# A change to a kernel

A Trainium2 kernel in raw Bass. Each change is traced through the code before it is run; then its result is given, and at the end why.

## The inputs

From the reference program:

~~~python
D_MODEL = 1024
BATCH = 1
SEQ = 2048
DEPTH = 1
DEC_BATCH = 8
DEC_SEQ = 16
PAST_LEN = 128
CHUNK = 64
D_MIX = D_MODEL
D_A = D_MIX // 2
D_B = D_MIX - D_A
N_GROUPS_A = 4
GROUP_DIM_A = D_A // N_GROUPS_A
GMLP_CHUNK = 128
N_HEADS_B = 8
HEAD_DIM_B = D_B // N_HEADS_B
LEFT_CHUNKS = 8
BAND = (LEFT_CHUNKS + 1) * CHUNK
MAX_REL = 128
N_REL = 2 * MAX_REL + 1
D_IN = 3 * D_A + 4 * D_B
ALPHA = (2 * DEPTH) ** 0.25
BETA = (8 * DEPTH) ** -0.25
LN_EPS = 1e-5
kernel_name = "hybrid_gmlp_bandattn_stream_step"
_drawn_inputs = setup_inputs
def setup_inputs(seed: int = 0) -> dict:
    key = jax.random.key(seed)
    ks = jax.random.split(key, 13)
    kv_past = min(LEFT_CHUNKS * CHUNK, PAST_LEN)
    def nrm(k, shape):
        return jax.random.normal(k, shape, jnp.float32)
    return {
        'x_prompt': nrm(ks[0], (BATCH, SEQ, D_MODEL)),
        'x_sample': nrm(ks[1], (DEC_BATCH, DEC_SEQ, D_MODEL)),
        'cache_k': nrm(ks[2], (DEPTH, DEC_BATCH, kv_past, N_HEADS_B, HEAD_DIM_B)),
        'cache_v': nrm(ks[3], (DEPTH, DEC_BATCH, kv_past, N_HEADS_B, HEAD_DIM_B)),
        'w_in': nrm(ks[4], (DEPTH, D_MODEL, D_IN)) * (D_MODEL ** -0.5),
        'w_sgu': nrm(ks[5], (DEPTH, N_GROUPS_A, GMLP_CHUNK, GMLP_CHUNK)) * (GMLP_CHUNK ** -0.5),
        'b_sgu': 1.0 + 0.1 * nrm(ks[6], (DEPTH, N_GROUPS_A, GMLP_CHUNK)),
        'ln_v_g': 1.0 + 0.1 * nrm(ks[7], (DEPTH, D_A)),
        'ln_v_b': 0.02 * nrm(ks[8], (DEPTH, D_A)),
        'rel_bias': 0.2 * nrm(ks[9], (DEPTH, N_HEADS_B, N_REL)),
        'w_out': nrm(ks[10], (DEPTH, D_MIX, D_MODEL)) * (D_MIX ** -0.5 * BETA),
        'ln_g': 1.0 + 0.1 * nrm(ks[11], (DEPTH, D_MODEL)),
        'ln_b': 0.02 * nrm(ks[12], (DEPTH, D_MODEL)),
    }
def setup_inputs(seed=0):
    import zlib
    import numpy as np
    out = dict(_drawn_inputs(seed))
    spreads = {}
    factors = {'b_sgu': 4.051, 'ln_v_b': 2.957, 'rel_bias': 8.0, 'ln_b': 2.906}
    for name, (base, spread) in spreads.items():
        noise = np.random.default_rng([zlib.crc32(name.encode()), seed]).standard_normal(out[name].shape)
        drawn = base * np.exp(spread * noise) if base else spread * noise
        out[name] = __import__('jax').numpy.asarray(drawn.astype(out[name].dtype))
    for name, factor in factors.items():
        out[name] = (out[name] * factor).astype(out[name].dtype)
    return out
~~~

## The kernel

This version passes the check below. Parts that the changes do not touch are left out, as marked.

~~~python
import numpy as np
import concourse.bass as bass
from concourse import mybir
from contextlib import ExitStack
P = 128
D = 1024
KC = D // P
HK = KC // 2
SEQ = 2048
SB, SN = 8, 16
T = SEQ + SB * SN
TILES = T // P
PTILES = SEQ // P
GRP = 4
HD = 64
HEADS = 8
PAST = 128
SKEYS = PAST + SN
WIN = 640
CLIP = 128
REL = 6 * P
KEEP = 512
NEAR = 320
ALPHA = 2.0 ** 0.25
EPS = 1e-5
QSCALE = -(HD ** -0.5)
MASKED = 3.0e38
KR = 6
TAIL = 4
IDLE_PRODUCTS = 11
HALF_S = SB * SN // 2
# ... lines 32 to 34 left out
WIDTH = [512, 576]
# ... lines 36 to 39 left out
NP = len(PAIRS)
OPS = 7
ALL_PAIRS = PASSES * NP
SUM_OF = [0, 2, 0, 1, 0, 3, 2]
FINAL = [(0, 0), (1, 1), (1, 0), (0, 1)]
# ... lines 45 to 59 left out
def unit_of(n):
    pas, kind, g0 = pair_of(n // 4)
    dg, tb = FINAL[n % 4]
    return pas, kind, g0 + dg, tb
NUNITS = 4 * ALL_PAIRS
def counted(kinds):
    out = {}
    for n in range(NUNITS):
        if unit_of(n)[1] in kinds:
            out[n] = len(out) + 1
    return out
U_COUNT = counted(("u",))
ZA_COUNT = counted(("za",))
HANDED = counted(("z", "za", "q", "k"))
U_UNITS = list(U_COUNT)
def stores():
    place, count, turn = {}, [0] * 4, 0
    def staged(event, slots, each):
        place[event] = [(s, count[s]) for s in slots]
        for s in slots:
            count[s] += each
    for event in EVENTS:
        if event[0] == "va":
            staged(event, [2 + event[1] % 2], 2 if event[1] == TILES - 1 else 1)
        elif event[0] == "v":
            if event[1] in (0, V_MID):
                place["before", event[1]] = list(count)
            staged(event, [event[1] % 4 if event[1] >= V_MID else 2 + event[1] % 2], 1)
            turn = 0
        elif event[2] >= 3:
# ... lines 90 to 98 stand in the diff
    out, count = {}, [0, 0]
    for n in range(NUNITS):
        pas, kind, _, tb = unit_of(n)
        if pas and kind == "k":
            count[n % 2] += 1 + tb
            out[n] = count[n % 2]
    return out, count
KT_AFTER, KT_ALL = k_tail_stores()
def step_builds(step):
    m, p = divmod(step, OPS)
    pas = m // NP
    first, last = pas * NP * OPS, (pas + 1) * NP * OPS
    out = []
    if step - first in FIRST_IN:
        out += [("op", pas * NP, FIRST_IN[step - first])]
    b, p_b = divmod(step - LAG, OPS)
    if step - LAG >= first and b + 1 < (pas + 1) * NP:
        out.append(("op", b + 1, p_b))
    return out + [("piece", pas + 1, j) for j in PIECES_IN.get(last - step, ())]
# ... lines 118 to 124 left out
    for pas in range(PASSES):
# ... lines 126 to 176 left out
UNITS = [(t, p) for t in range(PTILES) for p in range(GRP)]
# ... lines 178 to 198 left out
def key_runs(t):
# ... lines 200 to 203 left out
    first = (t - 4) % KR
    n = 2 if KR - first in (1, 2) else 3
    return [(first, n, 512 - n * P), ((first + n) % KR, 5 - n, 512)]
def score_columns(t):
    return (key_runs(t)[0][2], 512 if t == 2 else key_tiles(t) * P)
def skewed(s_skew, heads, queries, past, keys):
    first = WIN - 1 - past
    flat = s_skew.rearrange("h i m -> h (i m)")[heads, first:first + queries * REL]
    return flat.rearrange("h (i m) -> i h m", m=REL)[:, :, 0:keys]
def hybrid_stream_step(nc, x, x_t, x_tiles, w_tok, w_pair, w_o, w_sgu, b_sgu, ln_v_g, ln_v_b, ln_v_cols, rel_rev, ln_g, ln_b,
                       cache_k, cache_v, y_out, v_all, k_tail, gv_out):
# ... lines 215 to 218 left out
    with ctx:
        def dram(name, shape, dt=f32):
            return nc.dram_tensor(name, shape, dt).ap()
# ... lines 222 to 229 stand in the diff
        s_skew = dram("s_skew", [HEADS, P, REL + 1])
        base = -(-nc.sbuf_base // 64) * 64
        def at(name, offset, shape, dt=f32):
            return nc.alloc_sbuf_tensor_at(name, [P, *shape], dt, offset=base + offset)
        x_slot = 8 * HK * WIDTH[1]
        xo_h = [[at(f"xo_h{a}_{p}", x_slot * X_SLOT[a][p], [HK, n], f32r) for p in range(OPS)] for a, n in enumerate(WIDTH)]
        xo_l = [[at(f"xo_l{a}_{p}", x_slot * X_SLOT[a][p] + 4 * HK * n, [HK, n], f32r) for p in range(OPS)]
                for a, n in enumerate(WIDTH)]
        xo_f = [[at(f"xo_f{a}_{p}", x_slot * X_SLOT[a][p] + 4 * HK * n, [HK, n]) for p in range(OPS)]
                for a, n in enumerate(WIDTH)]
        lnvg, lnvb, bs, wt, wts = (at(name, x_slot * j + 8 * HK * WIDTH[0], shape) for j, (name, shape) in enumerate((
            ("lnvg", [512]), ("lnvb", [512]), ("bs", [GRP, P]), ("wt", [GRP, P]), ("wts", [GRP, P]))))
        copy_at = 8 * HK * WIDTH[1] * OPS
        copies = [at(f"copy{j}", copy_at + 4 * WIDTH[1] * i, [WIDTH[1]]) for j, i in enumerate((1, 0, 2))]
# ... lines 244 to 256 left out
        st = [at(f"st{s}", st_at + 4 * WIDTH[1] * s, [WIDTH[1]]) for s in range(4)]
        mixb_at = st_at + 16 * WIDTH[1]
        mixb = [at(f"mixb{s}", mixb_at + 4 * WIDTH[1] * s, [WIDTH[1]]) for s in range(2)]
        rel = at("rel", mixb_at, [512])
        cs_at = mixb_at + 8 * WIDTH[1]
        cs = [at(f"cs{s}", cs_at + 4 * WIDTH[1] * s, [WIDTH[1]]) for s in range(2)]
# ... lines 263 to 265 left out
        xt_h = [at(f"xt_h{b}", a, [HK, P], f32r) for b, a in enumerate(xt_at)]
        xt_l = [at(f"xt_l{b}", a + 2048, [HK, P], f32r) for b, a in enumerate(xt_at)]
        xt_f = [at(f"xt_f{b}", a + 2048, [HK, P]) for b, a in enumerate(xt_at)]
        here = cs_at + 8 * WIDTH[1]
# ... lines 270 to 274 left out
        stats_v, mv_v, rstd_v = at("stats_v", here + 96, [6]), at("mv_v", here + 128, [2]), at("rstd_v", here + 160, [1])
        shift_v, spare = at("shift_v", here + 256, [1]), at("spare", here + 192, [1])
        v_cols = at("v_cols", here + 224, [2 * GRP])
# ... lines 278 to 285 stand in the diff
        low, den, rden = (at(name, x_at[1] + 32256 + 64 * j, [SLOTS + 1]) for j, name in enumerate(("low", "den", "rden")))
        stats_o = at("stats_o", x_at[1] + 32448, [12])
        mv = [at(f"mv_o{s}", x_at[1] + 32512 + 64 * s, [2]) for s in range(2)]
        rstd = [at(f"rstd_o{s}", x_at[1] + 32640 + 64 * s, [1]) for s in range(2)]
        shift = [at(f"shift{s}", x_at[1] + 32672 + 64 * s, [1]) for s in range(2)]
        v = [at(f"v{s}", a, [512])
             for s, a in enumerate((mixb_at, mixb_at + 2048, cs_at, cs_at + 2048, x_at[2] + 20480, u_at + 5632))]
        wo_h = [at("wo_h0", x_at[2], [KC, 512], f32r), at("wo_h1", x_at[4], [KC, 512], f32r)]
        z = [at(f"z{s}", x_at[2] + 16384 + 2048 * s, [GRP, P]) for s in range(2)]
        wo_l = [at("wo_l0", x_at[3], [KC, 512], f32r), at("wo_l1", ring_at, [KC, 512], f32r)]
        wo_raw = [at("wo_raw0", x_at[3], [KC, 512]), at("wo_raw1", ring_at, [KC, 512])]
        yh = [at(f"yh{s}", x_at[3 + s] + 16384, [KC, P], f32r) for s in range(2)]
        yl = [at(f"yl{s}", x_at[3 + s] + 20480, [KC, P], f32r) for s in range(2)]
        yr = [at(f"yr{s}", x_at[3 + s] + 20480, [KC, P]) for s in range(2)]
        r = [at(f"r{s}", ring_at + 16384 + 4096 * s, [D]) for s in range(2)]
        gain, offset = at("gain", ring_at + 24576, [D]), at("offset", ring_at + 28672, [D])
# ... lines 302 to 311 left out
        s_ps = [ctx.enter_context(nc.psum_tensor(f"s_ps{h}", [P, 1024], f32)) for h in range(2)]
        pt_both = ctx.enter_context(nc.psum_tensor("pt_ps", [P, 2, 8, HD], f32))
# ... lines 314 to 341 left out
        xt_loaded = [[sem(f"xt_loaded{b}_{h}") for h in range(2)] for b in range(3)]
# ... lines 343 to 363 left out
        handed = sem("handed")
        u_gelu = sem("u_gelu")
        finished = sem("finished")
        za_scaled = sem("za_scaled")
        st_stored = [sem(f"st_stored{s}") for s in range(4)]
# ... lines 369 to 373 left out
        vn_ready = sem("vn_ready")
        mix_done = sem("mix_done")
        mix_copied = sem("mix_copied")
        mixb_loaded = [sem(f"mixb_loaded{s}") for s in range(2)]
        u_mixed = sem("u_mixed")
        ya_full = sem("ya_full")
        kf_stored = [sem(f"kf_stored{s}") for s in range(2)]
        qk_loaded = [sem(f"qk_loaded{s}") for s in range(2)]
        v_loaded = [sem(f"v_loaded{s}") for s in range(2)]
        z_loaded = [sem(f"z_loaded{s}") for s in range(2)]
        y_loaded = [sem(f"y_loaded{s}") for s in range(2)]
        r_loaded = [sem(f"r_loaded{s}") for s in range(2)]
        bias_loaded = sem("bias_loaded")
# ... lines 387 to 392 left out
        scored = sem("scored")
# ... lines 394 to 427 left out
        s_turned = sem("s_turned")
        s_copied = sem("s_copied")
        s_weighed = sem("s_weighed")
# ... lines 431 to 437 stand in the diff
            return held[:, m % 2, 0:WIDTH[0]] if SPLIT[pas] == 1 else held[:, :, 0:WIDTH[pas] // 2]
        def wide(held, pas):
            held = held[:, 0:WIDTH[pas]]
            return held if SPLIT[pas] == 1 else held.rearrange("p (c j) -> p c j", c=2)
        def unit_sum(n):
            pas, kind, _, tb = unit_of(n)
            return u[FINAL[n % 4][0]][tb] if kind == "u" or pas and kind == "k" else cs[n % 2]
        def key_slots(rows, i, first, count):
# ... lines 446 to 452 stand in the diff
            return s_ps[0][:, 0:512] if V_CYCLES + half > NU // 2 and half % 2 else out_ps[:]
        def out_free(half):
            return half - 1 if V_CYCLES + half > NU // 2 else half
# ... lines 456 to 461 left out
        def _(sp):
# ... lines 463 to 471 left out
            def load_xo(kc):
                for p, at_k, tb in ((0, kc, 0), (4, kc, 1), (6, HK + kc, 1), (3, HK + kc, 0)):
                    t0 = BLOCK_AT[0][tb]
                    sp.dma_start(xo_f[0][p][:, kc, :], x_t[:, at_k, t0:t0 + WIDTH[0]]).then_inc(xo_loaded[kc], 16)
            def load_xb(p):
                j = (0, 4, 3, 6).index(p)
                t0 = BLOCK_AT[1][j % 2]
                sp.dma_start(xo_f[1][p][:], x_t[:, HK * (j // 2):HK * (j // 2) + HK, t0:t0 + WIDTH[1]]).then_inc(xb_loaded[j], 16)
            def store_mix(t):
                sp.wait_ge(mix_copied, t + 1)
                s = STAGED["va", t][0][0]
                held = st[s][:, 0:512].rearrange("p (g t) -> p g t", g=GRP)
                if t < PTILES:
                    t0 = t * P + (HALF_S if t >= 12 else 0)
                    sp.dma_start(s_mix[:, :, t0:t0 + P].rearrange("g c t -> c g t"), held).then_inc(st_stored[s], 16)
                else:
                    for tb in range(2):
                        t0 = BLOCK_AT[1][tb] + KEEP
                        sp.dma_start(s_mix[:, :, t0:t0 + HALF_S].rearrange("g c t -> c g t"),
                                     held[:, :, tb * HALF_S:(tb + 1) * HALF_S]).then_inc(st_stored[s], 16)
            def load_mixb(j):
                pas, _, g, tb = unit_of(U_UNITS[j])
                t0 = BLOCK_AT[pas][tb]
                sp.dma_start(mixb[j % 2][:, 0:WIDTH[pas]], s_mix[g, :, t0:t0 + WIDTH[pas]]).then_inc(mixb_loaded[j % 2], 16)
            def store_unit(n):
                pas, kind, g, tb = unit_of(n)
                if kind == "u":
                    return
# ... lines 500 to 511 stand in the diff
                    if pas and kind in ("z", "za"):
                        dst = (s_z if kind == "z" else s_y)[PTILES, :, g, tb * HALF_S:(tb + 1) * HALF_S]
                        sp.dma_start(dst, st[s][:, KEEP:WIDTH[1]]).then_inc(st_stored[s], 16)
                if n in KT_AFTER:
                    sp.dma_start(k_tail[g, :, KEEP + tb * HALF_S:KEEP + (tb + 1) * HALF_S],
                                 unit_sum(n)[:, KEEP:WIDTH[1]]).then_inc(kf_stored[n % 2], 16)
                    if tb:
                        sp.dma_start(k_tail[g, :, 0:KEEP], unit_sum(n)[:, 0:KEEP]).then_inc(kf_stored[n % 2], 16)
            def mixb_after(n):
                if n in U_COUNT:
                    j = U_COUNT[n] - 1
                    if j + 2 < len(U_UNITS) and j + 2 not in (8, 9):
                        sp.wait_ge(u_mixed, j + 1)
                        load_mixb(j + 2)
            def store_v(t):
                s = STAGED["v", t][0][0]
# ... lines 528 to 535 stand in the diff
                sp.dma_start(v[t % KR][:], v_all[t * P:t * P + P, :]).then_inc(v_loaded[t % 2], 16)
            def load_z(t):
                sp.dma_start(z[t % 2][:], s_z[t]).then_inc(z_loaded[t % 2], 16)
            def load_y(n):
# ... lines 540 to 562 left out
            for t in range(TILES):
# ... lines 564 to 585 left out
                if t == 13:
                    for last in (6, 7):
                        s, stored = STAGED["va", last][0]
                        sp.wait_ge(st_stored[s], 16 * (stored + 1))
# ... lines 590 to 592 left out
            for pas in range(PASSES):
                for m in range(NP * pas, NP * pas + NP):
                    for p in range(OPS):
# ... lines 596 to 613 left out
                            mixb_after(4 * m - 2 + p)
                        if m == NP - 1 and p in (3, 5, 6):
                            sp.wait_ge(proj_done, DONE["f", m, p - 1])
                            load_xb({3: 4, 5: 0, 6: 6}[p])
                        if m == ALL_PAIRS - 1 and p == 1:
                            sp.wait_ge(ya_full, len(ZA_COUNT))
                            sp.wait_ge(u_mixed, len(U_UNITS))
                            for s in range(2):
                                sp.wait_ge(kf_stored[s], 16 * KT_ALL[s])
                            for h in range(2):
                                load_xt("v", V_SPLIT, h)
                sp.wait_ge(added, 4 * NP * (pas + 1))
                store_unit(4 * NP * (pas + 1) - 1)
                if pas == 0:
                    for t in range(V_MID // 2):
                        store_v(t)
                    for last in (TILES - 2, TILES - 1):
                        s, stored = STAGED["va", last][0]
                        sp.wait_ge(st_stored[s], 16 * (stored + 1 + (last == TILES - 1)))
# ... lines 633 to 641 left out
            for s in range(4):
                sp.wait_ge(st_stored[s], 16 * STAGED["before", V_MID][s])
# ... lines 644 to 656 left out
            for cycle in range(CYCLES + 2):
                t = cycle // 2
                if cycle % 2 == 0 and 1 <= t < PTILES - 1:
                    sp.wait_ge(scored, 2 * GRP * t)
# ... lines 661 to 690 left out
                for b in at_cycle(cycle, 3):
                    if b < SB - 1:
                        sp.wait_ge(s_weighed, b + 1)
                        load_values(b + 1)
                if cycle % 2 == 1 and 1 <= t < PTILES - 1:
                    sp.wait_ge(weighed, GRP * t)
                    if t == 1:
                        for s in range(2):
                            sp.wait_ge(kf_stored[s], 16 * KT_ALL[s])
                    if t == 3:
                        sp.wait_ge(ya_full, len(ZA_COUNT))
                    load_v(t + 1)
                    sp.wait_ge(gated, t)
                    load_z(t + 1)
                for b in at_cycle(cycle, 0):
# ... lines 706 to 715 left out
                if cycle == V_CYCLES:
                    load_keys(0)
                    sp.wait_ge(st_stored[3], 16 * STORES[3])
                    sp.wait_ge(st_stored[0], 16 * STORES[0])
                    load_values(0)
                    for h in range(HEADS):
                        src = skewed(s_skew, slice(h, h + 1), SN, PAST, SKEYS)[:, 0, :]
                        sp.dma_start(sbias[h * SN:(h + 1) * SN, :], src).then_inc(sbias_loaded, 16)
                    sp.dma_start(zs[:], s_z[TILES - 1]).then_inc(zs_loaded, 16)
                    sp.dma_start(gain[:], ln_g.partition_broadcast(P)).then_inc(ln_loaded, 16)
                    sp.dma_start(offset[:], ln_b.partition_broadcast(P)).then_inc(ln_loaded, 16)
            for n in range(TILES - 2, TILES):
                for part in range(2):
                    at_d = slice(D // 2 * part, D // 2 * (part + 1))
                    sp.wait_ge(last_ready, 2 * (n - POOL_TILES) + part + 1)
                    sp.dma_start(y_out[n * P:n * P + P, at_d], r[n % 2][:, at_d]).then_inc(r_stored[n % 2], 16)
            for s in range(2):
                n_stores = sum(2 if n >= TILES - 2 else 1 for n in range(s, TILES, 2))
                sp.wait_ge(r_stored[s], 16 * n_stores)
            sp.wait_ge(gv_stored, 16)
            for s in range(2):
                sp.wait_ge(kf_stored[s], 16 * KT_ALL[s])
            for s in range(2):
                sp.wait_ge(st_stored[s], 16 * STORES[s])
                sp.wait_ge(st_stored[2 + s], 16 * STORES[2 + s])
        @block.gpsimd
        def _(pool):
# ... lines 743 to 750 left out
            def keep_past(m, held, need):
                pool.wait_ge(held, need)
# ... lines 753 to 755 left out
            def sum_x(j):
                p, kc = X_SUMS[0][j]
                out, first, second = {1: (1, 4, 0), 2: (2, 6, 1), 4: (4, 6, 4), 5: (5, 3, 2)}[p]
# ... lines 759 to 761 left out
                nc.gpsimd.tensor_tensor(xo_f[0][out][:, kc, :], xo_f[0][first][:, kc, :], xo_f[0][second][:, kc, :],
                                        ALU.subtract).then_inc(x_summed, 1)
            def sum_w(m, i):
# ... lines 765 to 777 left out
                if i == 1:
                    nc.gpsimd.tensor_tensor(s2[:], s1[:], a11[:], ALU.subtract).then_inc(w_summed, 1)
                if i == 2:
                    nc.gpsimd.tensor_tensor(a21[:], a11[:], a21[:], ALU.subtract).then_inc(w_summed, 1)
                if i == 3:
                    nc.gpsimd.tensor_tensor(s4[:], a12[:], s2[:], ALU.subtract).then_inc(w_summed, 1)
            def gate_u(n):
                if n not in U_COUNT:
                    return
                pas, _, _, tb = unit_of(n)
                j = U_COUNT[n] - 1
                held = unit_sum(n)[:, 0:WIDTH[pas]]
                pool.wait_ge(mixb_loaded[j % 2], 16 * (j // 2 + 1))
                pool.wait_ge(u_gelu, j + 1)
                nc.gpsimd.tensor_tensor(held, held, mixb[j % 2][:, 0:WIDTH[pas]], ALU.mult).then_inc(u_mixed, 1)
            for t in range(TILES):
# ... lines 794 to 800 left out
                nc.gpsimd.tensor_scalar(shift_v[:], mv_v[:, 0:1], rstd_v[:], -1.0,
                                        ALU.mult, ALU.mult).then_inc(shift_v_ready, 1)
# ... lines 803 to 808 left out
            for pas in range(PASSES):
                first = NP * pas
# ... lines 811 to 824 left out
            nc.gpsimd.memset(bias[HD:P, 0:HD], MASKED).then_inc(far_ready, 1)
# ... lines 826 to 834 left out
            for n in range(TILES):
# ... lines 836 to 839 left out
                if n < POOL_TILES:
                    pool.wait_ge(rstd_ready, n + 1)
                    nc.gpsimd.tensor_scalar(shift[n % 2][:], mv[n % 2][:, 0:1], rstd[n % 2][:], -1.0,
                                            ALU.mult, ALU.mult).then_inc(shifted, 1)
                    pool.wait_ge(centred, n + 1)
                    nc.gpsimd.tensor_tensor(r[n % 2][:], r[n % 2][:], gain[:], ALU.mult).then_inc(scaled, 1)
                    pool.wait_ge(scaled, n + 1)
                    nc.gpsimd.tensor_tensor(r[n % 2][:], r[n % 2][:], offset[:], ALU.add).then_inc(r_ready, 1)
        @block.scalar
        def _(act):
# ... lines 850 to 853 left out
            def w_high_part(what):
                if what[0] == "piece":
                    _, stage, j = what
                    act.wait_ge(piece_loaded[j], 16 * (stage + 1))
                    nc.scalar.activation(wp[:, j, 0, :], wp_raw[:, j, 1, :], ACT.Copy).then_inc(w_high, 1)
                    return
                _, m, p = what
# ... lines 861 to 870 left out
                nc.scalar.activation(wf[:, p, 0], operand[p][:], ACT.Copy).then_inc(w_high, 1)
            def xt_high_part(kind, t, h):
                b = xt_place(kind, t, h)
                act.wait_ge(xt_loaded[xt_signal(kind, t)][h], 16 * (xt_loads_before(kind, t) + 1))
                nc.scalar.activation(xt_h[b][:], xt_f[b][:], ACT.Copy).then_inc(xt_high, 1)
            def xo_high_part(a, kc, p):
# ... lines 877 to 885 left out
                nc.scalar.activation(xo_h[a][p][:, kc, :], xo_f[a][p][:, kc, :], ACT.Copy).then_inc(xo_high, 1)
            def copy_shared(i):
                act.wait_ge(q_part, i + 1)
                act.wait_ge(added, 4 * NP - (3, 1, 0, 0)[i])
                if i == 3:
                    act.wait_ge(finished, FINISHED[4 * NP - 2])
                nc.scalar.activation(shared[i][:, 0:512], v_ps[i], ACT.Copy).then_inc(q_copied, 1)
            def normalise_va(t):
                act.wait_ge(shift_v_ready, t + 1)
                nc.scalar.activation(st[t % 2][:, 0:512], st[t % 2][:, 0:512], ACT.Identity, bias=shift_v[:],
                                     scale=rstd_v[:]).then_inc(vn_ready, 1)
            def copy_sum(m, p):
# ... lines 898 to 905 left out
                nc.scalar.activation(wide(copies[p // 2], pas), sum_at(p, m), ACT.Copy).then_inc(copied, 1)
            def hand(n):
                pas, kind, g, tb = unit_of(n)
                held = unit_sum(n)[:, 0:WIDTH[pas]]
                act.wait_ge(added, n + 1)
                if kind == "u":
                    nc.scalar.activation(held, held, ACT.Gelu).then_inc(u_gelu, 1)
                    return
                s, stored = STAGED["unit", n][0]
                if stored:
                    act.wait_ge(st_stored[s], 16 * stored)
                out = st[s][:, 0:WIDTH[pas]]
                if kind in ("z", "za"):
                    nc.scalar.activation(out, held, ACT.Tanh, scale=0.5).then_inc(handed, 1)
                    return
                scale = QSCALE if kind == "q" else 1.0
# ... lines 922 to 928 stand in the diff
                act.wait_ge(st_stored[s], 16 * stored)
                nc.scalar.activation(st[s][:, 0:512], v_ps[t], ACT.Copy).then_inc(tile_evac, 1)
            for j in KO[:2]:
                load_piece(0, j)
            act.wait_ge(const_ready, 2)
            nc.scalar.activation(spare[:], eps[:], ACT.Copy)
# ... lines 935 to 946 left out
            for t in range(TILES):
# ... lines 948 to 958 left out
                nc.scalar.activation(st[t % 2][:, 0:512], tile_ps[t % 4], ACT.Gelu).then_inc(tile_evac, 1)
# ... lines 960 to 967 left out
            for pas in range(PASSES):
                first, last = NP * pas * OPS, NP * (pas + 1) * OPS
# ... lines 970 to 1034 left out
            def copy_turned(unit):
# ... lines 1036 to 1038 left out
                if n > 4:
                    act.wait_ge(turned, TURNED_BEFORE[unit] + 2)
                    for half in range(2):
                        held = pt[unit % 2][:, 8:10, HD * half:HD * half + HD]
                        nc.scalar.activation(held, fifth_ps[half].rearrange("p (g t) -> p g t", g=2), ACT.Copy).then_inc(pt_copied, 1)
# ... lines 1044 to 1047 left out
                held = pt[unit % 2][:, 0:m, :].rearrange("p g (h t) -> p h g t", h=2)
                nc.scalar.activation(held, pt_both[:, :, 0:m, :], ACT.Copy).then_inc(pt_copied, 1)
# ... lines 1050 to 1061 left out
            def place_stream(b):
# ... lines 1063 to 1067 left out
                nc.scalar.activation(kt[:, :, PAST:SKEYS], ks[:, :, at_b], ACT.Copy).then_inc(q_ready, 1)
                nc.scalar.activation(qd[0:HD, :, 0:SN], qs[0:HD, :, at_b], ACT.Copy).then_inc(q_ready, 1)
                nc.scalar.activation(qd[HD:P, :, SN:2 * SN], qs[HD:P, :, at_b], ACT.Copy).then_inc(q_ready, 1)
            def copy_stream(b):
                if b == 0:
                    act.wait_ge(st_stored[0], 16 * STORES[0])
# ... lines 1074 to 1076 left out
                nc.scalar.activation(pts[:, 0, :], s_ps[0][:, 0:P], ACT.Copy).then_inc(s_copied, 1)
                nc.scalar.activation(pts[0:SN, 1, :], s_ps[0][0:SN, P:2 * P], ACT.Copy).then_inc(s_copied, 1)
            def keep_sums(b):
# ... lines 1080 to 1082 left out
                nc.scalar.activation(so[:], o_ps[:, 0:P], ACT.Copy).then_inc(so_kept, 1)
            def y_high_part(n):
                act.wait_ge(y_loaded[n % 2], 16 * (n // 2 + 1))
                if n < PTILES:
                    act.wait_ge(gated, n + 1)
                    nc.scalar.activation(yh[n % 2][:], yr[n % 2][:], ACT.Copy).then_inc(y_high, 1)
                else:
                    act.wait_ge(ys_ready, 2 * SB)
                    nc.scalar.activation(yh[n % 2][:, GRP:KC, :], ysb[:], ACT.Copy)
                    nc.scalar.activation(yh[n % 2][:, 0:GRP, :], yr[n % 2][:, 0:GRP, :], ACT.Copy).then_inc(y_high, 1)
            def centre(n):
                act.wait_ge(shifted, n + 1)
                nc.scalar.activation(r[n % 2][:], r[n % 2][:], ACT.Identity, bias=shift[n % 2][:],
                                     scale=rstd[n % 2][:]).then_inc(centred, 1)
            def high_wo(j):
                h, k0 = j // 4, 2 * (j % 4)
                held = (slice(None), slice(k0, k0 + 2), slice(None))
                act.wait_ge(wo_loaded[j], 16)
                nc.scalar.activation(wo_h[h][held], wo_raw[h][held], ACT.Copy).then_inc(wo_high, 1)
# ... lines 1102 to 1143 left out
        def _(dve):
            def w_low_part(what):
                dve.wait_ge(w_high, BUILT[what])
                if what[0] == "piece":
                    j = what[2]
                    nc.vector.tensor_tensor(wp[:, j, 1, :], wp_raw[:, j, 1, :], wp[:, j, 0, :].bitcast(f32),
                                            ALU.subtract).then_inc(w_ready, 1)
                else:
                    p = what[2]
                    nc.vector.tensor_tensor(wf[:, p, 1], operand[p][:], wf[:, p, 0].bitcast(f32),
                                            ALU.subtract).then_inc(w_ready, 1)
            def sum_w(m, i):
# ... lines 1156 to 1162 left out
                if i == 1:
                    nc.vector.tensor_tensor(s2[:], s1[:], a11[:], ALU.subtract).then_inc(w_summed, 1)
                if i == 2:
                    nc.vector.tensor_tensor(a21[:], a11[:], a21[:], ALU.subtract).then_inc(w_summed, 1)
                if i == 3:
                    nc.vector.tensor_tensor(s4[:], a12[:], s2[:], ALU.subtract).then_inc(w_summed, 1)
            def xt_low_part(kind, t, h):
# ... lines 1170 to 1174 left out
                nc.vector.tensor_tensor(xt_l[b][:], xt_f[b][:], xt_h[b][:].bitcast(f32),
                                        ALU.subtract).then_inc(xt_ready, 1)
            def xo_low_part(a, kc, p):
                dve.wait_ge(xo_high, x_pieces(a, kc, p))
                dve.wait_ge(x_summed, sums_before_low(a, kc, p))
                nc.vector.tensor_tensor(xo_l[a][p][:, kc, :], xo_f[a][p][:, kc, :], xo_h[a][p][:, kc, :].bitcast(f32),
                                        ALU.subtract).then_inc(xo_ready, 1)
            def sum_xb(p):
                out, first, second = {1: (1, 4, 0), 2: (2, 6, 1), 4: (4, 6, 4), 5: (5, 3, 2)}[p]
# ... lines 1184 to 1187 left out
                for kc in range(HK):
# ... lines 1189 to 1191 left out
                    nc.vector.tensor_tensor(xo_f[1][out][:, kc, :], xo_f[1][first][:, kc, :], xo_f[1][second][:, kc, :],
                                            ALU.subtract).then_inc(x_summed, 1)
            def add_sums(m, p):
# ... lines 1195 to 1198 left out
                    dve.wait_ge(rel_stored, 32)
                if n == 4 * NP:
                    dve.wait_ge(x_summed, 32)
                    dve.wait_ge(xo_ready, x_pieces(1, HK - 1, 5))
                if n == 5:
                    dve.wait_ge(gv_stored, 16)
                if n - 4 in KT_AFTER and n in KT_AFTER:
                    dve.wait_ge(kf_stored[n % 2], 16 * KT_AFTER[n - 4])
                dve.wait_ge(proj_done, DONE["f", m, p])
                dve.wait_ge(copied, 3 * m + (1 if p == 3 else 3))
                nc.vector.tensor_tensor(wide(unit_sum(n), pas), sum_at(p, m) if p != 4 else sum_at(1, m),
                                        wide(copies[COPY_OF[p - 3]], pas), ALU.add).then_inc(added, 1)
            def add_shared(t):
                s, stored = STAGED["v", t][0]
                dve.wait_ge(proj_done, DONE["v", t])
                dve.wait_ge(q_copied, 4)
                dve.wait_ge(tile_evac, tile_number("v", t) - 1)
                dve.wait_ge(st_stored[s], 16 * stored)
                nc.vector.tensor_tensor(st[s][:, 0:512], v_ps[t], shared[t - 4][:, 0:512], ALU.add).then_inc(tile_evac, 1)
            def finish_unit(n):
                pas, kind, _, tb = unit_of(n)
                if kind == "u":
                    return
                src = unit_sum(n)[:, 0:WIDTH[pas]]
                held = st[STAGED["unit", n][0][0]][:, 0:WIDTH[pas]]
                dve.wait_ge(handed, HANDED[n])
                if kind == "z":
                    nc.vector.scalar_tensor_tensor(out=held, in0=held, scalar=1.0, in1=src, op0=ALU.add,
                                                   op1=ALU.mult).then_inc(finished, 1)
                if kind == "za":
                    nc.vector.scalar_tensor_tensor(out=held, in0=held, scalar=1.0, in1=src, op0=ALU.add,
                                                   op1=ALU.mult).then_inc(za_scaled, 1)
                    dve.wait_ge(za_scaled, ZA_COUNT[n])
                    dve.wait_ge(u_mixed, ZA_COUNT[n])
# ... lines 1233 to 1245 stand in the diff
            nc.vector.tensor_copy(xt_h[b][:], xt_f[b][:]).then_inc(first_high, 1)
            w_low_part(("piece", 0, KO[0]))
            for t in range(2):
# ... lines 1249 to 1257 left out
            def evacuate_mix(t):
                s, stored = STAGED["va", t][0]
                dve.wait_ge(mix_done, t + 1)
                dve.wait_ge(mix_b_ready, GRP if t < PTILES else 2 * GRP)
                if stored:
                    dve.wait_ge(st_stored[s], 16 * stored)
                for g in range(GRP):
                    at_g = slice(g * P, (g + 1) * P)
# ... lines 1266 to 1269 left out
            for t in range(TILES):
# ... lines 1271 to 1288 left out
                if t == 1:
                    dve.wait_ge(cols_loaded, 32)
                    dve.wait_ge(row_sums, 2)
                    for g in range(GRP):
                        nc.vector.scalar_tensor_tensor(out=mix_b[:, g, :], in0=row_ps[0][:, g * P:(g + 1) * P],
                                                       scalar=v_cols[:, GRP + g:GRP + g + 1], in1=bs[:, g, :],
                                                       op0=ALU.mult, op1=ALU.add).then_inc(mix_b_ready, 1)
                    for g in range(GRP):
                        add, row = bs[:, g, 0:SN], row_ps[1][:, g * SN:(g + 1) * SN]
                        nc.vector.scalar_tensor_tensor(out=mix_bs[:, g, :].rearrange("p (b n) -> p b n", n=SN),
# ... lines 1299 to 1301 left out
                                                       op0=ALU.mult, op1=ALU.add).then_inc(mix_b_ready, 1)
                if t == 3:
# ... lines 1304 to 1307 left out
                    nc.vector.tensor_scalar(rel_in[0:HEADS, :], rel_in[0:HEADS, :], far[0:HEADS, :], -1.0,
                                            ALU.subtract, ALU.mult).then_inc(rel_shifted, 1)
            for pas in range(PASSES):
                first, last = NP * pas * OPS, NP * (pas + 1) * OPS
                for step in range(first, last):
# ... lines 1313 to 1315 left out
                    if (m, p) == (0, 5):
                        dve.wait_ge(lnv_loaded, 32)
                        dve.wait_ge(vn_ready, TILES)
                        nc.vector.tensor_tensor(cs[1][:, 0:512], st[0][:, 0:512], lnvg[:], ALU.mult).then_inc(gv_scaled, 1)
# ... lines 1320 to 1363 left out
            def add_bias(unit, h):
# ... lines 1365 to 1368 left out
                if t >= 2:
                    first, block0 = (0, 0) if t >= 4 else ((384, 64) if t == 2 else (P, 64))
                    held = bias[:, first:first + n // 2]
                    b = bass.AP(held.tensor, held.offset, [held.ap[0], [near + block0 - first, 2], [1, n // 2]])
                    src = s_ps[h][:, c0:c0 + n].rearrange("p (a b) -> p a b", a=2)
                    out = prob[s][:, 0:n].rearrange("p (a b) -> p a b", a=2)
                else:
                    b, src, out = bias[:, near + NEAR - n:near + NEAR], s_ps[h][:, 0:n], prob[s][:, 0:n]
                dve.wait_ge(scored, 2 * unit + h + 1)
# ... lines 1378 to 1380 left out
            def add_stream_bias(b):
                if b == 0:
                    dve.wait_ge(sbias_loaded, 16 * HEADS)
                    dve.wait_ge(st_stored[0], 16 * STORES[0])
# ... lines 1385 to 1391 left out
            def normalise(unit, h):
                if not 0 <= unit < NU:
                    return
                t, _ = UNITS[unit]
                lo, n = P if t == 2 else 0, score_columns(t)[1]
                s, count = slot(unit, h), 2 * unit + h + 1
                dve.wait_ge(expd, count)
                nc.vector.reciprocal(rden[:, s:s + 1], den[:, s:s + 1]).then_inc(rden_ready, 1)
                dve.wait_ge(rden_ready, count)
                nc.vector.tensor_scalar(prob[s][:, lo:n], prob[s][:, lo:n], rden[:, s:s + 1], None,
                                        ALU.mult).then_inc(normed, 1)
# ... lines 1403 to 1415 left out
            def gate_stream(b):
# ... lines 1417 to 1422 left out
                for h in range(2):
                    rows = slice(HD * h, HD * h + HD)
# ... lines 1425 to 1462 left out
            def low_wo(j):
                h, k0 = j // 4, 2 * (j % 4)
                held = (slice(None), slice(k0, k0 + 2), slice(None))
# ... lines 1466 to 1514 left out
        def _(pe):
# ... lines 1516 to 1669 left out
            def scores(unit):
# ... lines 1671 to 1673 left out
                if p == 0:
                    pe.wait_ge(qk_loaded[t % 2], 32 * (t // 2 + 1))
# ... lines 1676 to 1686 left out
                        pe.wait_ge(s_copied, 2 * (b + 1))
                    for b in at_cycle(unit // 2, 3):
                        pe.wait_ge(ys_ready, 2 * (b + 1))
                runs = key_runs(t)
# ... lines 1691 to 1704 stand in the diff
                pe.wait_ge(biased, 4 * cycle + 2)
                for p in range(GRP):
                    last = nc.tensor.matmul(s_ps[0][2 * SN * p:2 * SN * (p + 1), 0:SKEYS], qd[:, p, :], kt[:, p, :],
                                            start=True, stop=True)
                last.then_inc(s_scored, 1)
            def turn(unit):
                if not 0 <= unit < NU:
                    return
                t, _ = UNITS[unit]
                nk = key_tiles(t)
                pe.wait_ge(normed, 2 * unit + 2)
                if has_fifth(unit):
# ... lines 1717 to 1719 left out
                    for h in range(2):
                        for half in range(2):
                            rows = slice(HD * half, HD * half + HD)
                            last = nc.tensor.transpose(fifth_ps[half][:, HD * h:HD * h + HD],
                                                       prob[slot(unit, h)][rows, 4 * P:5 * P], ident[rows, rows])
                            if h == 1:
                                last.then_inc(turned, 1)
# ... lines 1727 to 1731 left out
                for i in range(blocks):
                    b, h = i // 2, i % 2
                    for half in range(2):
                        rows = slice(HD * half, HD * half + HD)
                        last = nc.tensor.transpose(pt_both[:, half, i, :], prob[slot(unit, h)][rows, lo + b * P:lo + (b + 1) * P],
                                                   ident[rows, rows])
                        if i == blocks - 1:
                            last.then_inc(turned, 1)
            def turn_stream(b, cycle):
                pe.wait_ge(s_normed, b + 1)
                pe.wait_ge(biased, 4 * cycle + 2)
                nc.tensor.transpose(s_ps[0][:, 0:P], prob_s[:, 0:PAST], ident[:]).then_inc(s_turned, 1)
                nc.tensor.transpose(s_ps[0][0:SN, P:2 * P], prob_s[:, PAST:SKEYS], ident[:]).then_inc(s_turned, 1)
            def weigh(unit):
# ... lines 1746 to 1759 left out
                for b in range(nk):
                    for h in range(2):
                        last = nc.tensor.matmul(o_ps[64 * h:64 * h + 64, p * P:(p + 1) * P],
# ... lines 1763 to 1765 left out
                last.then_inc(weighed, 1)
            def weigh_stream(b, cycle):
# ... lines 1768 to 1770 left out
                for src, vals in ((pts[:, 0, :], vc), (pts[0:SN, 1, :], vnew)):
                    n = PAST if vals is vc else SN
                    for g in range(GRP):
                        cols = slice(2 * SN * g, 2 * SN * (g + 1))
                        last = nc.tensor.matmul(o_ps[cols, 0:P], src[:, cols], vals[0:n, g * P:(g + 1) * P],
                                                start=vals is vc, stop=vals is vnew, skip_group_check=True,
                                                tile_position=(0, 2 * SN * g))
                last.then_inc(s_weighed, 1)
            def turn_back(b, cycle):
                pe.wait_ge(so_kept, b + 1)
                pe.wait_ge(biased, 4 * cycle + 2)
                nc.tensor.transpose(s_ps[1][:, P:2 * P], so[:], ident[:]).then_inc(so_back, 1)
            def project_out(n, h, c0, c1):
# ... lines 1784 to 1793 left out
                for c in range(c0, c1):
                    for a, (y, w) in enumerate(((yh, wo_h), (yh, wo_l), (yl, wo_h))):
                        last = nc.tensor.matmul(out_bank(half), y[n % 2][:, c, :], w[h][:, c, :],
                                                start=c == 0 and a == 0, stop=c == KC - 1 and a == 2)
                if c1 == KC:
                    last.then_inc(out_done, 1)
# ... lines 1800 to 1866 left out
~~~

## The check

Each version is built for the chip and then run in the instruction-level simulator with its race detector on. The run must end, and the outputs must be finite and agree with the reference within bounds. A version can fail by a data race, a semaphore race, a deadlock, NaN or inf, wrong values, a read of memory that it has not written, or a refusal by the build. The simulator fills memory that was never written with NaN and refuses most reads of bytes that still belong to an earlier tile.

## Change 1, to the kernel above

~~~diff
--- before.py
+++ after.py
@@ -90,9 +90,8 @@
             n = 4 * event[1] + event[2] - 3
             pas, kind = unit_of(n)[:2]
             if kind != "u":
-                n_slots = 2 if kind in "qk" else 1
-                staged(("unit", n), [(turn + j) % 4 for j in range(n_slots)], 2 if pas and kind in ("z", "za") else 1)
-                turn += n_slots
+                staged(("unit", n), [turn % 4], 2 if pas and kind in ("z", "za") else 1)
+                turn += 1
     return place, count
 STAGED, STORES = stores()
 def k_tail_stores():
@@ -222,8 +221,8 @@
         def sem(name):
             return ctx.enter_context(nc.semaphore(name))
         s_mix = dram("s_mix", [GRP, P, T])
-        s_q = dram("s_q", [PTILES, P, 2, GRP, P])
-        s_k = dram("s_k", [PTILES, P, 2, GRP, P])
+        s_q = dram("s_q", [PTILES, P, GRP, P])
+        s_k = dram("s_k", [PTILES, P, GRP, P])
         s_z = dram("s_z", [TILES, P, GRP, P])
         s_y = dram("s_y", [TILES, P, GRP, P])
         s_rel = dram("s_rel", [HEADS, REL])
@@ -278,8 +277,8 @@
         here += 288
         slab = ctx.enter_context(nc.sbuf_tensor("slab", [P, (here + base - nc.sbuf_base) // 4], f32))
         x_at = [0, 32768, 65536, 90112, 114688]
-        q = [at(f"q{s}", x_at[0] + 4096 * s, [2 * GRP, P], f32r) for s in range(2)]
-        k = at("k", x_at[0] + 8192, [KR, 2 * GRP, P], f32r)
+        q = [at(f"q{s}", x_at[0] + 2048 * s, [GRP, P]) for s in range(2)]
+        k = at("k", x_at[0] + 4096, [KR, GRP, P])
         bias = at("bias", x_at[1], [2 * NEAR + HEADS * NEAR])
         prob = [at(f"prob{s}", x_at[1] + 12800 + 2560 * s, [WIN]) for s in range(SLOTS)]
         pt = [at("pt0", x_at[1] + 27136, [10, P]), at("pt1", u_at, [10, P])]
@@ -431,7 +430,7 @@
         so_kept = sem("so_kept")
         so_back = sem("so_back")
         ys_ready = sem("ys_ready")
-        FINISHED = counted(("z", "q", "k"))
+        FINISHED = counted(("z",))
         LAST_F = DONE["f", ALL_PAIRS - 1, OPS - 1]
         def sum_at(p, m):
             held, pas = sums[SUM_OF[p]], m // NP
@@ -446,7 +445,7 @@
             if first + count <= KR:
                 return k[rows, first:first + count, i, :]
             held = k[rows, first, i, :]
-            return bass.AP(held.tensor, held.offset, [held.ap[0], [(1 - KR) * 2 * GRP * P, 2], [1, P]])
+            return bass.AP(held.tensor, held.offset, [held.ap[0], [(1 - KR) * GRP * P, 2], [1, P]])
         def slot(unit, h):
             return (2 * unit + h) % SLOTS
         def out_bank(half):
@@ -500,12 +499,14 @@
                 tile0 = BLOCK_TILE[pas][tb]
                 if kind == "za":
                     sp.wait_ge(ya_full, ZA_COUNT[n])
+                elif kind in "qk":
+                    sp.wait_ge(handed, HANDED[n])
                 else:
                     sp.wait_ge(finished, FINISHED[n])
-                for a, (s, _) in enumerate(STAGED["unit", n]):
+                for s, _ in STAGED["unit", n]:
                     held = st[s][:, 0:KEEP].rearrange("c (t j) -> c t j", j=P)
                     if kind in "qk":
-                        dst = (s_q if kind == "q" else s_k)[tile0:tile0 + 4, :, a, g, :]
+                        dst = (s_q if kind == "q" else s_k)[tile0:tile0 + 4, :, g, :]
                     else:
                         dst = (s_z if kind == "z" else s_y)[tile0:tile0 + 4, :, g, :]
                     sp.dma_start(dst.rearrange("t c j -> c t j"), held).then_inc(st_stored[s], 16)
@@ -528,8 +529,8 @@
                 sp.wait_ge(tile_evac, tile_number("v", t))
                 sp.dma_start(v_all[t * P:t * P + P, :], st[s][:, 0:512]).then_inc(st_stored[s], 16)
             def load_qk(t):
-                sp.dma_start(q[t % 2][:].bitcast(f32), s_q[t].rearrange("c a g j -> c (a g) j")).then_inc(qk_loaded[t % 2], 16)
-                sp.dma_start(k[:, t % KR].bitcast(f32), s_k[t].rearrange("c a g j -> c (a g) j")).then_inc(qk_loaded[t % 2], 16)
+                sp.dma_start(q[t % 2][:], s_q[t]).then_inc(qk_loaded[t % 2], 16)
+                sp.dma_start(k[:, t % KR], s_k[t]).then_inc(qk_loaded[t % 2], 16)
             def load_v(t):
                 s, before = STAGED["v", t][0]
                 sp.wait_ge(st_stored[s], 16 * (before + 1))
@@ -922,7 +923,7 @@
                 if pas:
                     nc.scalar.activation((qs if kind == "q" else ks)[:, g, tb * HALF_S:(tb + 1) * HALF_S],
                                          held[:, KEEP:WIDTH[1]], ACT.Copy, scale=scale)
-                nc.scalar.activation(out.bitcast(f32r), held, ACT.Copy, scale=scale).then_inc(handed, 1)
+                nc.scalar.activation(out, held, ACT.Copy, scale=scale).then_inc(handed, 1)
             def copy_v(t):
                 s, stored = STAGED["v", t][0]
                 act.wait_ge(proj_done, DONE["v", t])
@@ -1233,13 +1234,6 @@
                     nc.vector.scalar_tensor_tensor(out=held, in0=held, scalar=0.5,
                                                    in1=u[FINAL[n % 4][0]][tb][:, 0:WIDTH[pas]],
                                                    op0=ALU.mult, op1=ALU.mult).then_inc(ya_full, 1)
-                if kind in "qk":
-                    s_low, stored = STAGED["unit", n][1]
-                    if stored:
-                        dve.wait_ge(st_stored[s_low], 16 * stored)
-                    nc.vector.scalar_tensor_tensor(out=st[s_low][:, 0:WIDTH[pas]].bitcast(f32r), in0=src,
-                                                   scalar=QSCALE if kind == "q" else 1.0, in1=held,
-                                                   op0=ALU.mult, op1=ALU.subtract).then_inc(finished, 1)
             nc.vector.memset(st[3][:, 0:P], 1.0).then_inc(warm_ready, 1)
             b = xt_place("va", 0, 0)
             dve.wait_ge(xt_loaded[xt_signal("va", 0)][0], 16)
@@ -1691,14 +1685,12 @@
                 for first, count, at_c in runs:
                     if at_c == 512 and has_fifth(unit - 2):
                         pe.wait_ge(pt_copied, COPIES_BEFORE[unit - 2] + 2)
-                    for i, (a, c) in enumerate(((0, 0), (0, 1), (1, 0))):
-                        for h in range(2):
-                            rows = slice(HD * h, HD * h + HD)
-                            last = nc.tensor.matmul(s_ps[h][:, at_c:at_c + count * P], q[t % 2][rows, a * GRP + p, :],
-                                                    key_slots(rows, c * GRP + p, first, count),
-                                                    start=i == 0, stop=i == 2)
-                            if i == 2 and first == runs[-1][0] and at_c == runs[-1][2]:
-                                last.then_inc(scored, 1)
+                    for h in range(2):
+                        rows = slice(HD * h, HD * h + HD)
+                        last = nc.tensor.matmul(s_ps[h][:, at_c:at_c + count * P], q[t % 2][rows, p, :],
+                                                key_slots(rows, p, first, count), start=True, stop=True)
+                        if first == runs[-1][0] and at_c == runs[-1][2]:
+                            last.then_inc(scored, 1)
             def stream_scores(b, cycle):
                 pe.wait_ge(k_loaded, 16 * (b + 1))
                 pe.wait_ge(q_ready, 3 * (b + 1))
~~~

### Trace

**Step 1: the hunks in order.**
- `stores()`: q and k units take one staging slot, and `turn` advances by one.
- `s_q`, `s_k`: the high/low axis goes, giving [16,128,4,128].
- `q`, `k` in SBUF: now f32; q moves to 0 and 2048, k to 4096.
- `FINISHED`: counts only z units.
- `key_slots`: wrap step becomes `(1 - KR) * GRP * P`.
- `store_unit`: q/k wait on `handed`; `dst` loses index `a`.
- `load_qk`: plain f32 loads.
- `hand`: q/k written as f32.
- `finish_unit`: the low-part DVE operation and its increment of `finished` go.
- `scores`: one fp32 product replaces three f32r products.

**Step 2: staging slots.** Per pass, 512 output columns give four groups, times two blocks: eight units per kind. Non-u kinds are z, za, q, k. The old turn total was 8+8+16+16 = 48; the new one is 32. Both are 0 mod 4, so a closing z pair uses slots 0..3 before and after. Any unit reuses a slot four turns later. `staged` records `count[s]` before its own addition, and `hand` waits `16 * stored`. For a q unit the store is one DMA per slot, matching `each` = 1. For z/za in pass 1 the second DMA is still counted as 2. Do fixed slot readers drift? The DVE reads `st[0]` at `(m, p) == (0, 5)`. The first unit was at turn 0 before and still is, so nothing moves there. Later users such as `STAGED["before", V_MID]` and `STORES` are recomputed from the same table, and v tiles choose slots by `event[1]`, not by `turn`.

**Step 3: does `handed` prove what the store reads?** In `hand`, a q unit waits `added, n + 1`, then writes `out` with `then_inc(handed, 1)` attached to that write. `store_unit` waits `HANDED[n]`, which counts z, za, q, k in unit order. All increments come from the Scalar engine, whose queue is strict FIFO, so value HANDED[n] means unit n is written. The z branch still waits `finished`, incremented only in `if kind == "z"`, so first z gives 1 and the last 16. Counts and increments agree.

**Step 4: k_tail.** For pass 1 k units the DMA reads `unit_sum(n)`, written by the DVE add. The add increments `added`, Scalar waits on it, and `handed` releases SP. The chain is complete without `finished`. Reuse of the u buffer is held by `dve.wait_ge(kf_stored[n % 2], 16 * KT_AFTER[n - 4])`.

**Step 5: could the DVE overwrite `cs[n % 2]` while Scalar still reads it?** Removing the low part might have removed the order. However `finish_unit` still executes `dve.wait_ge(handed, HANDED[n])` for q and k, above the kind branches. Scalar's reads of unit n, including the earlier copy to `qs`/`ks`, precede that increment. The next add into the same `cs` follows on the DVE. That line closes it.

**Step 6: remaining users of `FINISHED`.** `copy_shared` has `if i == 3: act.wait_ge(finished, FINISHED[4 * NP - 2])`. If unit 4·NP−2 were q or k, this lookup would now be a KeyError while building. `PAIRS` is left out, so look at other constraints. The old dictionary contained this key, so the kind is z, q or k. In pass 1, at `m == ALL_PAIRS - 1 and p == 1`, SP waits for all `KT_ALL`, all `ya_full` and all `u_mixed`; the last pair there is thus neither k, za nor u. If both passes share an order, z or q remains. Nothing printed decides between them. With z last the key exists, and the wait still means that the DVE has finished reading `cs[0]`. Placing z last would suit attention, which needs q and k first, but this is only an inference. This stays the open risk.

**Step 7: SBUF layout.** One q buffer is 4·128·4 = 2048 bytes, so q0 is 0..2048 and q1 is 2048..4096. k is 6·2048 = 12288, ending at 16384. The old end was 8192 + 24576 = 32768, so no neighbour is newly covered. An `xo` slot is 8·4·576 = 18432 bytes. The first old load, q0 at 0 and k[0] at 8192, already lay in slot 0; every new address lies in slot 0 too. No load reaches a slot whose release could come later.

**Step 8: shapes.** `s_q[t]` is [128,4,128], as is `q[t % 2]`; `k[:, t % KR]` is [128,4,128]. The store destination is [4,128,128] rearranged to c t j, against `held` with 512 columns as 4×128. Both sides are f32, so no DMA cast arises. Each (tile, group) is written by one unit: two blocks of four tiles in each pass cover 16 tiles.

**Step 9: key runs.** For t=4, first=0: runs (0,3) at column 128 and (3,2) at 512. For t=6, first=2: (2,3), then (5,2), which wraps. The wrap step is −5·512 = −2560 elements, which is exactly slot 5 to slot 0 in the new row. For t=9, first=5: n=2, wrap again, then (1,3). No access leaves the tensor.

**Step 10: the products.** Rows are 0..63 and 64..127, with both operands on the same rows, and both are f32. Is fp32 at row 64 legal? The printed `turn` transposes f32 `prob` on `rows` starting at 64 through the same engine. The Trainium skill's TensorE page allows moving widths up to 512 for all dtypes; the widest run here is 512. A run ends at or before column 512 or starts there, so none crosses a bank. `start=True, stop=True` needs no partial sum; clearing bits in a bank harms nothing complete. h=0 and h=1 use separate `s_ps` tensors, so different row tiles do not meet in one bank.

**Step 11: `scored`.** Only the last run increments, once for each h, so a unit adds 2. `add_bias` waits `2 * unit + h + 1`: h=0's last product comes first. TensorE products complete in program order, so all of that head's runs are finished. SP's wait of `2 * GRP * t` keeps the same meaning for q and k reuse.

**Step 12: values.** Old high+low products approximated fp32; full fp32 operands lose nothing. `QSCALE` is applied once in `hand`, to q only, and k keeps 1.0. Stream queries still come from `qs` and `ks`, untouched.

**Step 13: weighing.** Removed increments, slot counts, layout and wrap step all agree in printed code. The riskiest new access is the next DVE add over `cs` beside Scalar's read, closed by `dve.wait_ge(handed, HANDED[n])`. The unresolved place is the key `4 * NP - 2`, which would stop the build if q closed a pass. The forecast is a pass, with a build refusal as the main alternative.

Verdict before the run: it passes the check (chance of passing: 80 in 100).

### Result

The version failed with a semaphore race.

~~~text
SemaphoreRace: DVE (I-4810) waits for semaphore $179 kf_stored0 >= 16, which can be met by SP (I-519) (incremented it to 16) and also by SP (I-526) (incremented it to 32): on hardware the wait may pass after either.
~~~

## Trying a fix

The DVE wait for `kf_stored0 >= 16` fits `16 * KT_AFTER[n - 4]` in `add_sums`, for the first unit of the second k pair. Even units have `tb` 0, so `KT_AFTER` counts 1, 2, 3, 4: SP I-519 is likely the first unit's tail store (16), I-526 that of the unit two later (32). Nothing printed makes the second wait for the first. The change sets it off, with the DVE's low-slot wait gone and one staging slot for each k unit; Scalar's `handed` now releases these stores. A cure is to make the uncounted increment follow the DVE wait or the counted increments. Odd units, with two stores each, have the same slip. Making SP await every earlier tail store of that parity cures both, without adding a dependence on DVE progress.

~~~diff
--- before.py
+++ after.py
@@ -515,4 +515,6 @@
                         sp.dma_start(dst, st[s][:, KEEP:WIDTH[1]]).then_inc(st_stored[s], 16)
                 if n in KT_AFTER:
+                    if KT_AFTER[n] > 1 + tb:
+                        sp.wait_ge(kf_stored[n % 2], 16 * (KT_AFTER[n] - 1 - tb))
                     sp.dma_start(k_tail[g, :, KEEP + tb * HALF_S:KEEP + (tb + 1) * HALF_S],
                                  unit_sum(n)[:, KEEP:WIDTH[1]]).then_inc(kf_stored[n % 2], 16)
~~~

Even units wait for 16, 32, 48 and odd units for 32, 64, 96 before adding to their semaphore. Each later increment is then ordered after all increments that a DVE wait counts, and SP's own wait precedes the increments it does not count. The awaited DMAs are already issued, so no deadlock cycle arises. Totals stay unchanged. The remaining risk is an order that `finished` supplied in left-out code, hidden behind this first message. Chance of passing: 80 in 100.

The patched version passed the check.

The run confirms that, with these waits, the message is gone and no hidden fault follows; the patched version was not run on a chip. The patch cures the fault. SP now issues a unit's tail stores only after the tail stores of the earlier units of the same parity have landed, so tail stores of different units of one parity no longer overlap. What `finished` did for these stores before the change lies partly in left-out lines, among them the call of `finish_unit`.

## Why change 1 failed

The deciding rule: an increment that a wait does not count is safe when it is ordered after the wait, or after the increments that the wait counted. Here it was ordered after neither. Before the change the store waited for `finished`, raised on the DVE, the engine that also waits on `kf_stored`. That this kept the later store's increment after the DVE wait, or after the counted increment, cannot be read from the printed code.

The Trainium skill's DMA page says why it matters: two DMAs in flight on one semaphore can fill its count with early engine completions. On a chip (not run) the add could overwrite a buffer still being read into `k_tail`, so harm is possible.

The trace in hindsight. Step 4 went wrong. It said "The chain is complete without `finished`" and took `kf_stored` as holding the reuse of the buffer. It checked that the data were ready for the store, and assumed that the count could come only from unit n−4. `k_tail_stores` shows `count[n % 2] += 1 + tb`, so n−2 adds to the same semaphore. The new `handed` gate gives that store no printed order after the DVE wait. Both facts are printed.

Step 5 looked at `cs` as the buffer of every q and k unit, but `unit_sum` puts pass 1 k units in `u`. Step 13 then named `cs` as the riskiest access and missed the shared semaphore. The missing key feared in Step 6 did not occur, since the checker reported on a built program and the patched version passed.

To carry over. When a store's gate moves from one engine's semaphore to another's, recheck every semaphore that the store increments: for each wait on it below the final count, it is enough that every increment that the wait does not count comes after that wait, or after the increments that the wait counts.
